# Hybrid SSD and attention layer, mLSTM layer, and feed-forward blocks

A Trainium2 kernel in Tile, and a series of changes to it. Each change is traced through the code, then its result is given.

The kernel runs 512 tokens of 1024 features, held as feature-major tiles of 128 partitions, through a layer that joins SSD heads with an attention, an mLSTM layer, and feed-forward blocks. Most float32 products are made as three F32R matmuls of a high and a low part, with weights streamed as "raw", "hi" and "lo" tiles. `Recorder` first collects every engine call; `order()` then chooses an issue order and `issue` replays the calls, a tile being created when the first call that uses it is issued. Work tiles come from 71 "slot" buffers, small per-token values from "sm" and "keep" tags of 12 buffers each, and matmul results from the "proj" and "work" PSUM tags. Waits between engines follow from the tracked reads and writes of each tile.

## The inputs

The reference program's inputs, by name, type and shape:

~~~text
x: float32 [1, 512, 1024]
norm_w: float32 [2, 2, 1024]
hy_in_w: float32 [1, 1024, 5648]
ssd_conv_w: float32 [1, 4, 1536]
ssd_conv_b: float32 [1, 1536]
ssd_dt_bias: float32 [1, 16]
ssd_a_log: float32 [1, 16]
ssd_d: float32 [1, 16]
ssd_norm_w: float32 [1, 1024]
sb_q_norm_w: float32 [1, 64]
sb_k_norm_w: float32 [1, 64]
hy_out_w: float32 [1, 2048, 1024]
ml_in_w: float32 [1, 1024, 3088]
ml_i_b: float32 [1, 8]
ml_f_b: float32 [1, 8]
ml_norm_w: float32 [1, 1024]
ml_out_w: float32 [1, 1024, 1024]
ffn_up_w: float32 [2, 1024, 5632]
ffn_conv_w: float32 [2, 3, 5632]
ffn_conv_b: float32 [2, 5632]
ffn_down_w: float32 [2, 2816, 1024]
~~~

## The kernel

This version passes the check below. Parts that the changes do not touch are left out, as marked.

~~~python
import heapq
import math
import re
import numpy as np
import concourse.bass as bass
import concourse.tile as tile
from concourse import mybir
F32 = mybir.dt.float32
F32R = mybir.dt.float32r
AF = mybir.ActivationFunctionType
ALU = mybir.AluOpType
AX = mybir.AxisListType
PSUM = bass.MemoryType.PSUM
P = 128
T = 512
NB = 4
KD = 8
EPS = 1e-6
NEG = -1e30
FF = 22
DFF = 2816
def _feat(w):
    k, n = w.shape
    return list(w.reshape(k // P, P, n // P, P).transpose(2, 1, 0, 3))
def _tok(w):
    return list(w.reshape(4, 2, P, -1).transpose(0, 2, 1, 3))
def _units(i):
# ... lines 28 to 30 left out
    qw, kw, vw = hy[:, 2576:3600], hy[:, 3600:4624], hy[:, 4624:5648]
    xbc, z = _feat(hy[:, 1024:2560]), _feat(hy[:, 0:1024])
    wo = i["hy_out_w"][0]
    oa, ob = _feat(wo[:1024]), _feat(wo[1024:])
    for kind, n in [x for _, xs in L0_PLAN for x in xs]:
        if kind == "xbc":
            u.append(xbc[n])
        elif kind == "kqv":
            c = slice(P * n, P * n + P)
            dt = hy[:, 2560:2576] if n == 0 else hy[:, 0:0]
# ... lines 41 to 58 left out
    u += _feat(i["ml_out_w"][0])
    u += _ffn_units(i, 1)
    return u
def _ffn_units(i, l):
    u = []
    up = _feat(i["ffn_up_w"][l])
    for j in range(FF):
        u += [up[j], up[FF + j]]
    dn = i["ffn_down_w"][l]
    parts = [_feat(dn[a:b]) for a, b in DOWN]
    for c in range(8):
        u += [p[c] for p in parts]
    return u
DOWN = [(0, 1024), (1024, 2048), (2048, 2816)]
X = lambda kind, *ns: [(kind, n) for n in ns]
L0_PLAN = [
    (None, X("kqv", 0) + X("xbc", 8, 10, 0, 1, 2, 3)),
    (("ssd", 0), X("xbc", 9, 11, 4)),
    (("ssd", 1), X("xbc", 5, 6, 7) + X("z", 0)),
    (("ssd", 2), X("z", 1) + X("kqv", 1)),
    (("ssd", 3), X("kqv", 2) + X("z", 2, 3)),
    (("att", 0), X("kqv", 3) + X("z", 4)),
    (("att", 1), X("kqv", 4) + X("z", 5)),
    (("att", 2), X("kqv", 5) + X("z", 6)),
    (("att", 3), X("kqv", 6) + X("z", 7)),
    (("att", 4), X("kqv", 7) + X("a", 0)),
    (("att", 5), X("a", 1, 2)),
    (("att", 6), X("a", 3, 4)),
    (("att", 7), X("a", 5, 6, 7)),
]
STEPS = {"ssd": 10, "att": 6, "kqv": 6}
L1_ORDER = [("k", 0), ("q", 0), ("k", 1), ("q", 1), ("v", 0), ("k", 2), ("q", 2), ("k", 3), ("q", 3), ("v", 1)] + [
    ("o", n) for n in range(8)]
def _consts():
    a = np.arange(P)
    ident = np.eye(P)
    tri = (a[:, None] <= a[None, :]).astype(float)
    ones = np.ones((P, P))
    mask_s = np.where(a[None, :] >= a[:, None], 0.0, NEG)
    mask_a = np.where(a[None, :] < a[:, None], 0.0, NEG)
    sel = np.zeros((P, 16))
    sel[a[:16], a[:16]] = 1.0
    sel[32 + a[:16], a[:16]] = 1.0
    scan = np.concatenate([np.zeros((P, 384)), (a[None, :] >= a[:, None]).astype(float)], axis=1)
    return np.concatenate([ident, tri, scan, ones, mask_s, sel, -sel], axis=1).astype(np.float32)
C_ID, C_TRI, C_SCAN, C_ONE, C_MS, C_SEL, C_NSEL, C_N = 0, 128, 256, 768, 896, 1024, 1040, 1056
def _params(i):
    cols, off = [], {}
    def add(name, a):
        off[name] = sum(c.shape[1] for c in cols)
        cols.append(a)
# ... lines 110 to 113 left out
    for t in range(4):
        add(f"cw{t}", col(i["ssd_conv_w"][0, t]))
    add("cb", col(i["ssd_conv_b"][0]))
    add("sn", col(i["ssd_norm_w"][0]))
    add("D", col(np.repeat(i["ssd_d"][0], 64)))
    add("wq", col(np.tile(i["sb_q_norm_w"][0], 2)))
    add("wk", col(np.tile(i["sb_k_norm_w"][0], 2)))
# ... lines 121 to 125 left out
    rows = np.concatenate([i["ssd_dt_bias"][0], i["ssd_a_log"][0], i["ml_i_b"][0], i["ml_f_b"][0]])
    add("rows", np.broadcast_to(rows[None, :], (P, rows.size)))
    return np.ascontiguousarray(np.concatenate(cols, axis=1)), off
class View:
    def __init__(self, base, shape, chain=()):
        self.base, self.shape, self.chain = base, tuple(shape), chain
    def _then(self, shape, method, *args, **kw):
        return View(self.base, shape, self.chain + ((method, args, kw),))
    def __getitem__(self, idx):
        idx = idx if isinstance(idx, tuple) else (idx,)
        shape = []
        for i, d in enumerate(self.shape):
            if i >= len(idx):
                shape.append(d)
            elif isinstance(idx[i], slice):
                shape.append(len(range(*idx[i].indices(d))))
        return self._then(shape, "__getitem__", idx if len(idx) > 1 else idx[0])
    def rearrange(self, pattern, **sizes):
        side = lambda t: [x.strip("()").split() for x in re.findall(r"\([^)]*\)|\S+", t)]
        left, right = (side(t) for t in pattern.split("->"))
        known = dict(sizes)
        for names, d in zip(left, self.shape):
            have = math.prod(known[n] for n in names if n in known)
            for n in names:
                if n not in known:
                    known[n] = d // have
        return self._then([math.prod(known[n] for n in names) for names in right], "rearrange", pattern, **sizes)
    def bitcast(self, dt):
        return self._then(self.shape, "bitcast", dt)
    def unsqueeze(self, i):
        return self._then(self.shape[:i] + (1,) + self.shape[i:], "unsqueeze", i)
    def broadcast_to(self, shape):
        return self._then(shape, "broadcast_to", shape)
    def real(self):
        ap = self.base.real() if isinstance(self.base, VTile) else self.base
        for method, args, kw in self.chain:
            ap = getattr(ap, method)(*args, **kw)
        return ap
class VTile:
    def __init__(self, pool, shape, dt, tag, name, bufs):
        self.pool, self.shape, self.dt, self.tag, self.name, self.bufs = pool, shape, dt, tag, name, bufs
        self.psum = pool.space == PSUM
        self.made = None
    def real(self):
        if self.made is None:
            kw = {"tag": self.tag, "bufs": self.bufs} if self.tag else {}
            self.made = self.pool.real.tile(list(self.shape), self.dt, name=self.name, **kw)
        return self.made
class Pool:
    def __init__(self, real, bufs, space=None):
        self.real, self.bufs, self.space = real, bufs, space
    def tile(self, shape, dt, tag=None, name=None, bufs=None):
        t = VTile(self, tuple(shape), dt, tag, name, bufs or self.bufs)
        return View(t, shape)
# ... lines 180 to 182 left out
    def __init__(self, rec, name):
        self.rec, self.name = rec, name
    def __getattr__(self, method):
        return lambda *args, **kw: self.rec.add(self.name, method, args, kw)
LATENCY = {("scalar", "vector"): 131, ("vector", "scalar"): 128, ("vector", "vector"): 127, ("scalar", "scalar"): 140,
           ("scalar", "tensor"): 270, ("vector", "tensor"): 202, ("tensor", "scalar"): 197, ("tensor", "vector"): 197}
TABLES = {AF.Exp: 1, AF.Tanh: 1, AF.Sigmoid: 2, AF.Silu: 3}
class Recorder:
    def __init__(self):
        self.calls = []
        for e in ("tensor", "vector", "scalar", "gpsimd", "sync"):
            setattr(self, e, Engine(self, e))
    def add(self, engine, method, args, kw):
        c = Call()
        c.engine, c.method, c.args, c.kw, c.i = engine, method, args, kw, len(self.calls)
        views = [a for a in args if isinstance(a, View)] + [a for a in kw.values() if isinstance(a, View)]
        c.outs, c.ins = views[:1], views[1:]
        c.func = next((a for a in args if a in TABLES), None) if method == "activation" else None
        c.cost = self.cost(c)
        self.calls.append(c)
# ... lines 203 to 267 left out
        def offer(c):
            for t in needs.get(c.i, ()):
                key = (t.pool, t.tag)
                f = freed.setdefault(key, [])
                k = turn[t] - t.bufs
                if k >= len(f):
                    waiting.setdefault((key, k), []).append(c)
                    return
                if k >= 0:
                    c.ready = max(c.ready, f[k] + 100)
            heapq.heappush(soon[c.engine], (c.ready, c.i))
# ... lines 279 to 336 left out
    def issue(self, nc):
        for i in self.order():
            c = self.calls[i]
            r = lambda a: a.real() if isinstance(a, View) else a
            getattr(getattr(nc, c.engine), c.method)(*(r(a) for a in c.args), **{k: r(v) for k, v in c.kw.items()})
SAME_TABLE = 60
W_BUFS = 5
RAW_BUFS = 2
SLOTS = 71
SLOT = 520
class Net:
    def __init__(self, tc, pools, xT, w, sizes, pp, off, cc, out, dbg=None):
# ... lines 349 to 358 left out
        c = self.const.tile([P, C_N], F32, name="cc")
        self.cc, self.cc_src = c, View(cc, cc.shape)
        self.pp = self.const.tile([P, pp.shape[1]], F32, name="pp")
        self.pp_src = View(pp, pp.shape)
        self.ccr = r = self.const.tile([P, 3 * P + 32], F32R, name="ccr")
# ... lines 364 to 367 left out
    def name(self, s):
        self.n += 1
        return f"{s}_{self.n}"
    def slot(self, s="s", dt=F32, n=T):
        return self.slots.tile([P, SLOT], dt, tag="slot", name=self.name(s))[:, 0:n]
    def sm(self, s="m", n=64, dt=F32, tag="sm", bufs=None):
        t = self.small.tile([P, 64], dt, tag=tag, name=self.name(s))
        return t[:, 0:n]
    def ps(self, tag="pj"):
        pool = "proj" if tag == "pj" else "work"
        return self.psp.tile([P, T], F32, tag=pool, name=self.name(tag))
    def param(self, name, n=0, w=1):
        o = self.off[name] + n
        return self.pp[:, o : o + w]
    def show(self, name, ap):
        if self.dbg is not None and name in self.dbg:
            d = self.dbg[name]
            self.nc.sync.dma_start(View(d, d.shape), ap)
    def prefetch(self, held=0):
        nc = self.nc
        while self.wi < len(self.sizes) and len(self.wq) + held < W_BUFS:
# ... lines 389 to 392 left out
            raw = self.wp.tile([P, 1024], F32, tag="raw", bufs=RAW_BUFS, name=self.name("raw"))[:, 0:n]
            nc.sync.dma_start(raw, src)
            if n == P:
                hl = self.wp.tile([P, KD, 32], F32R, tag="hl", bufs=1, name=self.name("hl"))
# ... lines 397 to 401 left out
            hi = self.wp.tile([P, 1024], F32R, tag="hi", bufs=W_BUFS, name=self.name("hi"))[:, 0:n]
            lo = self.wp.tile([P, 1024], F32R, tag="lo", bufs=W_BUFS, name=self.name("lo"))[:, 0:n]
# ... lines 404 to 406 left out
    def unit(self, held=0):
        self.prefetch(held)
        u = self.wq.pop(0)
        self.prefetch(held + 1)
        return u
    def mm3(self, ps, a, b, start, stop):
        mm = self.nc.tensor.matmul
        mm(ps, a[0], b[0], start=start, stop=False)
        mm(ps, a[0], b[1], start=False, stop=False)
        mm(ps, a[1], b[0], start=False, stop=stop)
    def split(self, src, s="x", n=T):
        hi, lo = self.slot(s + "h", F32R, n), self.slot(s + "l", F32R, n)
        self.nc.scalar.copy(hi, src)
        self.nc.vector.tensor_tensor(lo, src, hi.bitcast(F32), op=ALU.subtract)
        return hi, lo
    def split_scaled(self, src, scale, s="x", n=T):
        hi, lo = self.slot(s + "h", F32R, n), self.slot(s + "l", F32R, n)
        self.nc.scalar.activation(hi, src, AF.Copy, scale=scale)
        self.nc.vector.scalar_tensor_tensor(lo, src, scale, hi.bitcast(F32), op0=ALU.mult, op1=ALU.subtract)
        return hi, lo
    def transpose(self, out, in_):
        k = in_.shape[0]
        self.nc.tensor.transpose(out, in_, self.ident[0:k, 0:k])
    def feat(self, ps, xs, u=None, start=True, stop=True):
        hi, lo = u or self.unit()
        k = hi.shape[-1] // P
        for j in range(k):
            c = slice(j * P, (j + 1) * P)
            self.mm3(ps, (hi[:, c], lo[:, c]), xs[j], start and j == 0, stop and j == k - 1)
    def tok_block(self, ps, xs, us, tb):
        t = slice(tb * P, (tb + 1) * P)
        n = us[0][0].shape[-1] // 2
        for k in range(KD):
            hi, lo = us[k // 2]
            c = slice((k % 2) * n, (k % 2 + 1) * n)
            self.mm3(ps[:, 0:n], (xs[k][0][:, t], xs[k][1][:, t]), (hi[:, c], lo[:, c]), k == 0, k == KD - 1)
    def rsqrt(self, y, x, n):
        v, I32 = self.nc.vector, mybir.dt.int32
        b, m = self.sm("nb", n), self.sm("nm", n)
        v.tensor_scalar(y.bitcast(I32), x.bitcast(I32), 1, None, op0=ALU.logical_shift_right)
        v.tensor_scalar(y.bitcast(I32), y.bitcast(I32), -1, 0x5F3759DF, op0=ALU.mult, op1=ALU.add)
        v.tensor_scalar(m, x, -0.5, None, op0=ALU.mult)
        for _ in range(3):
            v.tensor_tensor(b, y, y, op=ALU.mult)
            v.tensor_tensor(b, b, m, op=ALU.mult)
            v.scalar_tensor_tensor(y, b, 1.5, y, op0=ALU.add, op1=ALU.mult)
    def sumsq_add(self, acc, src, first):
        if first:
            self.nc.scalar.activation(acc, src, AF.Square)
            return
        sq = self.slot("sq")
        self.nc.scalar.activation(sq, src, AF.Square)
        self.nc.vector.tensor_tensor(acc, acc, sq, op=ALU.add)
    def rstd(self, acc, nfeat):
# ... lines 461 to 463 left out
        for tb in range(NB):
            for j, p in enumerate(parts):
                nc.tensor.matmul(ps[:, 2 * tb : 2 * tb + 2], p[:, tb * P : (tb + 1) * P], self.ones_r[:, 0:2], start=j == 0, stop=j == 1)
        var, r = self.sm("var", 4, tag="keep"), self.sm("rstd", 4, tag="keep")
        nc.vector.tensor_scalar(var, ps[:, 0 : 2 * NB : 2], 1.0 / nfeat, EPS, op0=ALU.mult, op1=ALU.add)
        nc.gpsimd.tensor_tensor(r, var, self.mhalf[:, 0:NB], op=ALU.pow)
        dg = self.slot("dg")
        nc.vector.tensor_tensor(self.v3(dg, NB), self.ident.unsqueeze(1).broadcast_to([P, NB, P]),
                                r.unsqueeze(2).broadcast_to([P, NB, P]), op=ALU.mult)
        pb = self.ps("tt")
        for j, p in enumerate(self.split(dg, "dg")):
            nc.tensor.matmul(pb, self.ones_r, p, start=j == 0, stop=j == 1)
        rb = self.slot("rb")
        nc.scalar.copy(rb, pb)
        return var, r, rb
    def norm(self, h, wname):
        acc = self.slot("acc")
        xs = [self.split_scaled(h[k], self.param(wname, k), "xn") for k in range(KD)]
        for k in range(KD):
            self.sumsq_add(acc, h[k], k == 0)
        var, r, rb = self.rstd(acc, 1024)
        return xs, var, r, rb
    def log1pexp(self, dst, e, n):
        v = self.nc.vector
        t, s, q, a = (self.sm("l", n) for _ in range(4))
        v.tensor_scalar(t, e, 2.0, None, op0=ALU.add)
        v.reciprocal(t, t)
        v.tensor_tensor(s, e, t, op=ALU.mult)
        v.tensor_tensor(q, s, s, op=ALU.mult)
        v.tensor_scalar(a, q, 1.0 / 17, None, op0=ALU.mult)
        for k in (15, 13, 11, 9, 7, 5, 3):
            v.scalar_tensor_tensor(a, a, 1.0 / k, q, op0=ALU.add, op1=ALU.mult)
        v.scalar_tensor_tensor(a, a, 1.0, s, op0=ALU.add, op1=ALU.mult)
        v.tensor_scalar(dst, a, 2.0, None, op0=ALU.mult)
    def gate_proj(self, xs, rb):
        nc = self.nc
        hl, _ = self.unit()
        ps = self.ps()
        for k in range(KD):
            for j in range(2):
                nc.tensor.matmul(ps[0:32, :], hl[:, k, :], xs[k][j], start=(k == 0 and j == 0), stop=(k == KD - 1 and j == 1))
        g = self.slot("g")
        nc.vector.tensor_tensor(g[0:32, :], ps[0:32, :], rb[0:32, :], op=ALU.mult)
        pt = self.ps("tt")
        for tb in range(NB):
            self.transpose(pt[:, tb * 32 : tb * 32 + 32], g[0:32, tb * P : (tb + 1) * P])
        a = self.slot("ga")
        nc.scalar.copy(a[:, 0:P], pt[:, 0:P])
        a3 = a[:, 0:P].rearrange("p (b c) -> p b c", b=NB)
        r = self.sm("gp", 64)
        nc.vector.tensor_tensor(r.rearrange("p (b c) -> p b c", b=NB), a3[:, :, 0:16], a3[:, :, 16:32], op=ALU.add)
        return r
    def v3(self, ap, b):
        return ap.rearrange("p (b c) -> p b c", b=b)
    def keep_causal(self, a):
        a3 = self.v3(a, NB)
        self.nc.gpsimd.affine_select(a3, in_=a3, compare_op=ALU.is_ge, fill=0.0, base=0, pattern=[[0, NB], [1, P]], channel_multiplier=-1)
    def ssd_gates(self, x):
        nc = self.nc
        e, ab, dt, da = self.sm("e"), self.sm("ab"), self.sm("dt", tag="keep"), self.sm("da", tag="keep")
        nc.vector.scalar_tensor_tensor(ab, x, -1.0, x, op0=ALU.mult, op1=ALU.max)
        nc.scalar.activation(e, ab, AF.Exp, scale=-1.0)
        self.log1pexp(dt, e, 64)
        nc.vector.scalar_tensor_tensor(dt, x, 0.0, dt, op0=ALU.max, op1=ALU.add)
        ea = self.sm("ea", 16)
        nc.scalar.activation(ea, self.param("rows", 16, 16), AF.Exp)
        nc.vector.scalar_tensor_tensor(self.v3(da, NB), self.v3(dt, NB), -1.0,
                                       ea.unsqueeze(1).broadcast_to([P, NB, 16]), op0=ALU.mult, op1=ALU.mult)
        ps = self.ps("tt")
        nc.tensor.matmul(ps[:, 0:64], self.tri, da, start=True, stop=True)
        nc.tensor.matmul(ps[:, 64:128], self.ones, da, start=True, stop=True)
        self.pacs, self.eacs, self.cd = (self.sm(s, tag="keep") for s in ("pacs", "eacs", "cd"))
        nc.vector.tensor_copy(self.pacs, ps[:, 0:64])
        nc.scalar.activation(self.eacs, ps[:, 0:64], AF.Exp)
        nc.scalar.activation(self.cd, ps[:, 64:128], AF.Exp)
        de = self.sm("de")
        nc.vector.tensor_tensor(de, ps[:, 64:128], self.pacs, op=ALU.subtract)
        nc.scalar.activation(de, de, AF.Exp)
        self.dt = dt
        self.dtd = self.sm("dtd", tag="keep")
        nc.vector.tensor_tensor(self.dtd, dt, de, op=ALU.mult)
        pf = self.ps("tt")
        for c in range(NB):
            nc.tensor.matmul(pf[0:16, c * P : (c + 1) * P], da[:, c * 16 : c * 16 + 16], self.tri, start=True, stop=True)
        self.acs = self.slot("acs", F32R)
        nc.gpsimd.memset(self.acs.bitcast(F32)[0:64, :], 0.0)
        nc.scalar.copy(self.acs[0:16, :], pf[0:16, :])
        nc.vector.tensor_tensor(self.acs[32:48, :], pf[0:16, :], self.acs[0:16, :].bitcast(F32), op=ALU.subtract)
    def xbc_tile(self, xs, rb, n):
        nc = self.nc
        ps = self.ps()
        self.feat(ps, xs)
        u, c = self.slot("u"), self.slot("c")
        nc.vector.tensor_tensor(u, ps, rb, op=ALU.mult)
        nc.scalar.activation(c, u, AF.Identity, scale=self.param("cw3", n), bias=self.param("cb", n))
        for d in (1, 2, 3):
            nc.vector.scalar_tensor_tensor(c[:, d:T], u[:, 0 : T - d], self.param(f"cw{3 - d}", n), c[:, d:T],
                                           op0=ALU.mult, op1=ALU.add)
        nc.scalar.activation(c, c, AF.Silu)
        return c
    def ssd_bc(self, b, c):
        nc = self.nc
        bs, cs = self.split(b, "b"), self.split(c, "c")
        pt = self.ps("tt")
        for k in range(3):
            self.transpose(pt[:, k * P : (k + 1) * P], b[:, k * P : (k + 1) * P])
        bt = self.split(pt[:, 0:384], "bt", 384)
        pc = self.ps("yy")
        for k in range(NB):
            s = slice(k * P, (k + 1) * P)
            self.mm3(pc[:, s], (bs[0][:, s], bs[1][:, s]), (cs[0][:, s], cs[1][:, s]), True, True)
        cb = self.slot("cb")
        nc.scalar.copy(cb, pc)
        self.keep_causal(cb)
        return cs, bt, cb
    def ssd_quad(self, q, xs, cs, bt, cb):
        nc, v = self.nc, self.nc.vector
        def hs(ap, c0, n, h0, nh):
            return ap.rearrange("p (b c) -> p b c", b=NB)[:, c0 : c0 + n, h0 : h0 + nh].unsqueeze(3).broadcast_to([P, n, nh, 64])
        v4 = lambda ap, nh: ap.rearrange("p (b c d) -> p b c d", c=nh, d=64)
        h0 = 4 * q
        pick = lambda t, c: t[c // 2][:, (c % 2) * 256 : (c % 2) * 256 + 256]
        pick2 = lambda t, c: (pick([x[0] for x in t], c), pick([x[1] for x in t], c))
        xe, xd = [self.slot("xe"), self.slot("xe", n=256)], []
        for k in range(2):
            pt = self.ps("tt")
            for c in range(NB):
                self.transpose(pt[:, c * P : (c + 1) * P], xs[k][:, c * P : (c + 1) * P])
            b, h = self.slot("xd"), h0 + 2 * k
            for j, n in ((0, 2), (1, 1)):
                o = xe[j].rearrange("p (b c d) -> p b c d", c=4, d=64)[:, :, 2 * k : 2 * k + 2, :]
                v.tensor_tensor(o, v4(pt[:, j * 256 : j * 256 + n * P], 2), hs(self.dtd, 2 * j, n, h, 2), op=ALU.mult)
# ... lines 596 to 601 left out
        for c in range(3):
            self.mm3(pick(ps, c), blk(bt, c), pick2(xe, c), True, True)
        st = [self.slot("st"), self.slot("st", n=256)]
        nc.scalar.copy(pick(st, 0), pick(ps, 0))
        for c in (1, 2):
            o = pick(st, c)
            v.tensor_tensor(v4(o, 4), v4(pick(st, c - 1), 4), hs(self.cd, c, 1, h0, 4), op=ALU.mult)
            v.tensor_tensor(o, pick(ps, c), o, op=ALU.add)
        ss = [self.split(st[0], "st"), self.split(st[1], "st", 256)]
        yield
        ps = [self.ps("yy"), self.ps("yy")]
        for c in range(3):
            self.mm3(pick(ps, c), blk(cs, c + 1), pick2(ss, c), True, True)
        yo = [self.slot("yo"), self.slot("yo", n=256)]
        for j, n in ((0, 2), (1, 1)):
            v.tensor_tensor(v4(yo[j], 4), v4(ps[j][:, 0 : n * 256], 4), hs(self.eacs, 2 * j + 1, n, h0, 4), op=ALU.mult)
        yield
        for k in range(2):
            x, d = xs[k], self.split(xd[k], "xd")
            y = self.slot("y")
            for e in range(2):
                h = h0 + 2 * k + e
                pe = self.ps("zz")
                nc.tensor.matmul(pe, self.sel[0:64, h : h + 1].broadcast_to([64, P]), self.acs[0:64, :], start=True, stop=True)
                m = self.slot("E")
                for c in range(NB):
                    nc.scalar.activation(m[:, c * P : (c + 1) * P], pe[:, c * P : (c + 1) * P], AF.Relu, scale=-1.0,
                                         bias=self.pacs[:, c * 16 + h : c * 16 + h + 1])
                nc.scalar.activation(m, m, AF.Exp, scale=-1.0)
                v.tensor_tensor(m, m, cb, op=ALU.mult)
                ms = self.split(m, "M")
                py = self.ps("yy")
                for c in range(NB):
                    f = slice(c * P + e * 64, c * P + e * 64 + 64)
                    self.mm3(py[0:64, c * P : (c + 1) * P], (d[0][:, f], d[1][:, f]), blk(ms, c), True, True)
                nc.scalar.copy(y[e * 64 : e * 64 + 64, :], py[0:64, :])
                yield
            pt = self.ps("tt")
            for c in range(3):
                self.transpose(pt[:, (c + 1) * P : (c + 2) * P], pick(yo, c)[:, k * P : (k + 1) * P])
            v.tensor_tensor(y[:, P:T], pt[:, P:T], y[:, P:T], op=ALU.add)
            v.scalar_tensor_tensor(x, x, self.param("D", 2 * q + k), y, op0=ALU.mult, op1=ALU.add)
            yield
    def z_tile(self, xs, rb, n, y, acc, first):
        nc = self.nc
        ps = self.ps()
        self.feat(ps, xs)
        z, s = self.slot("z"), self.slot("zs")
        nc.vector.tensor_tensor(z, ps, rb, op=ALU.mult)
        nc.scalar.activation(s, z, AF.Sigmoid)
        nc.vector.tensor_tensor(y, z, y, op=ALU.mult)
        nc.vector.tensor_tensor(y, y, s, op=ALU.mult)
        self.sumsq_add(acc, y, first)
    def kqv(self, xs, ev, r, pr, dt=None):
        nc, v = self.nc, self.nc.vector
        us = [self.unit(held=j) for j in range(4)]
# ... lines 658 to 660 left out
        for tb in range(NB):
# ... lines 662 to 666 left out
            if raw:
# ... lines 668 to 670 left out
                v.scalar_tensor_tensor(dt[:, tb * 16 : tb * 16 + 16], both[:, P : P + 16], rt, self.param("rows", 0, 16), op0=ALU.mult, op1=ALU.add)
            nc.scalar.activation(vh[:, b], src, AF.Copy, scale=rt)
            v.scalar_tensor_tensor(vl[:, b], src, rt, vh[:, b].bitcast(F32), op0=ALU.mult, op1=ALU.subtract)
            yield
        ss, f = self.sm("ss", 16), self.sm("f", 16)
        for j in range(2):
            sq = self.slot("sq")
            nc.scalar.activation(sq, st[j], AF.Square)
            v.tensor_reduce(ss[:, 8 * j : 8 * j + 8], self.v3(sq, 8), axis=AX.X, op=ALU.add)
        v.scalar_tensor_tensor(self.v3(ss, NB), self.v3(ss, NB), 1.0 / 64, ev.unsqueeze(2).broadcast_to([P, NB, 4]),
                               op0=ALU.mult, op1=ALU.add)
        self.rsqrt(f, ss, 16)
        for j in range(2):
            v.tensor_tensor(self.v3(st[j], 8), self.v3(st[j], 8), f[:, 8 * j : 8 * j + 8].unsqueeze(2).broadcast_to([P, 8, 64]), op=ALU.mult)
        yield
        pk, pq = self.ps("tt"), self.ps("tt")
# ... lines 687 to 691 left out
        for e in range(2):
# ... lines 693 to 695 left out
            nc.scalar.copy(kh[other], pk[own])
            v.tensor_tensor(kl[own], pk[own], kh[own].bitcast(F32), op=ALU.subtract)
            nc.scalar.activation(q[own], pq[own], AF.Copy, scale=self.wqk[own])
            v.scalar_tensor_tensor(q[other], pq[own], self.wqk[own], q[own].bitcast(F32), op0=ALU.mult, op1=ALU.subtract)
            K.append(kh)
            Q.append(q)
        self.kqv_of[pr] = (K, kl, Q, (vh, vl))
        yield
    def sb_pair(self, pr):
# ... lines 705 to 708 left out
        for e in range(2):
            rows = slice(e * 64, e * 64 + 64)
            py = self.ps("yy")
            for seg in ((0, 1), (2,), (3,)):
# ... lines 713 to 725 left out
                for tb, a, w in spans:
                    b = a + w
                    d = wt[:, b - P : b]
                    nc.gpsimd.affine_select(d, in_=d, compare_op=ALU.is_gt, fill=0.0, base=0, pattern=[[-1, P]], channel_multiplier=1)
                    rev, one = gt[:, a + 1 : b][:, ::-1], self.scan_mask[:, T - w + 1 : T][:, ::-1]
                    nc.vector.tensor_tensor_scan(rev, rev, one, 1.0, op0=ALU.mult, op1=ALU.max)
# ... lines 732 to 744 left out
    def ml_gates(self, xs, rb):
        nc, v = self.nc, self.nc.vector
        x = self.gate_proj(xs, rb)
        x3 = self.v3(x, NB)
        v.tensor_tensor(x3, x3, self.param("rows", 32, 16).unsqueeze(1).broadcast_to([P, NB, 16]), op=ALU.add)
        nc.scalar.activation(x, x, AF.Tanh, scale=1.0 / 15.0)
        v.tensor_scalar(x, x, 15.0, None, op0=ALU.mult)
        k3 = lambda t: t.rearrange("p (b c) -> p b c", b=NB)
        fc, ab, e, lf = (self.sm(s, 32) for s in ("fc", "ab", "e", "lf"))
        v.tensor_scalar(k3(fc), x3[:, :, 8:16], 0.0, None, op0=ALU.min)
        v.scalar_tensor_tensor(k3(ab), x3[:, :, 8:16], -1.0, x3[:, :, 8:16], op0=ALU.mult, op1=ALU.max)
        nc.scalar.activation(e, ab, AF.Exp, scale=-1.0)
        self.log1pexp(lf, e, 32)
        v.tensor_tensor(lf, fc, lf, op=ALU.subtract)
        ps = self.ps("tt")
        nc.tensor.matmul(ps[:, 0:32], self.tri, lf, start=True, stop=True)
        for c in range(NB):
            nc.tensor.matmul(ps[0:8, 32 + c : 33 + c], lf[:, c * 8 : c * 8 + 8], self.ones[:, 0:1], start=True, stop=True)
        b, g = self.sm("b", 32), self.sm("g", 4)
        v.tensor_copy(b, ps[:, 0:32])
        v.tensor_copy(g[0:8, :], ps[0:8, 32:36])
        d = self.sm("d", 32, tag="keep")
        v.tensor_tensor(k3(d), x3[:, :, 0:8], k3(b), op=ALU.subtract)
        pd = self.ps("tt")
        for c in range(NB):
            self.transpose(pd[0:8, c * P : (c + 1) * P], d[:, c * 8 : c * 8 + 8])
        M, mp = self.slot("M"), self.sm("mp", 8)
        dT = self.slot("dT")
        nc.scalar.copy(dT[0:8, :], pd[0:8, :])
        v.memset(mp[0:8, 0:1], 0.0)
        for c in range(NB):
# ... lines 776 to 778 left out
            if c < 3:
                v.tensor_tensor(mp[0:8, c + 1 : c + 2], g[0:8, c : c + 1], mp[0:8, 4 + c : 5 + c], op=ALU.add)
        self.mhl = self.slot("mhl", F32R)
        nc.gpsimd.memset(self.mhl.bitcast(F32)[0:64, :], 0.0)
        nc.scalar.copy(self.mhl[0:8, :], M[0:8, :])
        v.tensor_tensor(self.mhl[32:40, :], M[0:8, :], self.mhl[0:8, :].bitcast(F32), op=ALU.subtract)
        dg = self.sm("dg", 64)
        v.tensor_tensor(dg[0:8, :].rearrange("p (b c) -> p b c", b=8), self.ident[0:8, 0:8].unsqueeze(1).broadcast_to([8, 8, 8]),
                        mp[0:8, 0:8].unsqueeze(2).broadcast_to([8, 8, 8]), op=ALU.mult)
        pm = self.ps("tt")
        for c in range(NB):
            self.transpose(pm[:, c * 8 : c * 8 + 8], M[0:8, c * P : (c + 1) * P])
        nc.tensor.matmul(pm[:, 64:128], self.ones[0:8, :], dg[0:8, :], start=True, stop=True)
        mb = self.sm("mb", 64)
        v.tensor_copy(mb, pm[:, 64:128])
        self.wint, self.emt, self.eend, self.aold = (self.sm(s, 32, tag="keep") for s in ("wint", "emt", "eend", "aold"))
        v.tensor_tensor(self.wint, mb[:, 0:32], pm[:, 0:32], op=ALU.subtract)
        v.tensor_tensor(self.emt, b, pm[:, 0:32], op=ALU.add)
        v.tensor_tensor(self.eend, d, mb[:, 32:64], op=ALU.subtract)
        v.tensor_tensor(self.aold, mb[:, 0:32], mb[:, 32:64], op=ALU.subtract)
        for t, s in ((self.wint, 1.0), (self.emt, -1.0), (self.eend, 1.0), (self.aold, 1.0)):
            nc.scalar.activation(t, t, AF.Exp, scale=s)
        self.nd = self.sm("nd", 32, tag="keep")
        v.tensor_scalar(self.nd, d, -1.0, None, op0=ALU.mult)
    def ml_k(self, xs, rb, n):
        ps = self.ps()
        self.feat(ps, xs)
        k = self.slot("k")
        self.nc.vector.tensor_tensor(k, ps, rb, op=ALU.mult)
        self.mk[n] = (k, self.split(k, "k"))
    def ml_q(self, xs, rb, n):
        ps = self.ps()
        self.feat(ps, xs)
        q = self.slot("q")
        self.nc.vector.scalar_tensor_tensor(q, ps, 0.125, rb, op0=ALU.mult, op1=ALU.mult)
        self.mq[n] = self.split(q, "q")
    def ml_v(self, xs, r, half):
        nc = self.nc
        us = [self.unit(held=j) for j in range(4)]
        self.mv[half] = []
        for tb in range(NB):
            ps = self.ps()
            self.tok_block(ps, xs, us, tb)
            hi, lo = self.slot("vh", F32R, SLOT), self.slot("vl", F32R, SLOT)
            h3, l3, p3 = self.v3(hi, 4), self.v3(lo, 4), self.v3(ps, 4)
            rt = r[:, tb : tb + 1]
            nc.gpsimd.memset(h3[:, :, 128:129].bitcast(F32), 1.0)
            nc.gpsimd.memset(h3[:, :, 129:130].bitcast(F32), 0.0)
            nc.gpsimd.memset(l3[:, :, 128:130].bitcast(F32), 0.0)
            nc.scalar.activation(h3[:, :, 0:128], p3, AF.Copy, scale=rt)
            nc.vector.scalar_tensor_tensor(l3[:, :, 0:128], p3, rt, h3[:, :, 0:128].bitcast(F32), op0=ALU.mult, op1=ALU.subtract)
            self.mv[half].append((h3, l3))
            yield
    def ml_core(self, half):
        nc, v = self.nc, self.nc.vector
        V = self.mv[half]
        hc = lambda ap, c, n=4: ap[:, c * 8 + half * 4 : c * 8 + half * 4 + n]
        sws = []
        for hh in range(4):
            h = half * 4 + hh
            pr, rows = h // 2, slice((h % 2) * 64, (h % 2) * 64 + 64)
            (_, kk), qq = self.mk[pr], self.mq[pr]
            pe = self.ps("zz")
            nc.tensor.matmul(pe, self.nsel[0:64, h : h + 1].broadcast_to([64, P]), self.mhl[0:64, :], start=True, stop=True)
            E = self.slot("E")
            for c in range(NB):
                nc.scalar.activation(E[:, c * P : (c + 1) * P], pe[:, c * P : (c + 1) * P], AF.Relu, scale=-1.0,
                                     bias=self.nd[:, c * 8 + h : c * 8 + h + 1])
            nc.scalar.activation(E, E, AF.Exp, scale=-1.0)
            self.keep_causal(E)
            px = self.ps("yy")
            for c in range(NB):
                s = slice(c * P, (c + 1) * P)
                self.mm3(px[:, s], (kk[0][rows, s], kk[1][rows, s]), (qq[0][rows, s], qq[1][rows, s]), True, True)
            v.tensor_tensor(E, px, E, op=ALU.mult)
            sws.append(self.split(E, "sw"))
            yield
        kws = []
        for c in range(3):
            pt = self.ps("tt")
            for k in range(2):
                self.transpose(pt[:, k * P : (k + 1) * P], self.mk[half * 2 + k][0][:, c * P : (c + 1) * P])
            a = self.slot("kw", n=256)
            v.tensor_tensor(self.v3(a, 4), self.v3(pt[:, 0:256], 4), hc(self.eend, c).unsqueeze(2).broadcast_to([P, 4, 64]), op=ALU.mult)
            kws.append(self.split(a, "kw", 256))
        yield
        C, Cs = None, None
        outs = []
        for c in range(NB):
            s = slice(c * P, (c + 1) * P)
            num = self.slot("num", n=SLOT)
            n3 = self.v3(num, 4)
            for par in range(2):
                heads = (par, par + 2)
                pi = self.ps("yy")
                for j, hh in enumerate(heads):
                    self.mm3(pi[:, j * 130 : j * 130 + 130], (sws[hh][0][:, s], sws[hh][1][:, s]), (V[c][0][:, hh], V[c][1][:, hh]), True, True)
                nc.scalar.copy(n3[:, par::2, :], self.v3(pi[:, 0:260], 2))
                if c > 0:
                    po = self.ps("zz")
                    rows = slice(par * 64, par * 64 + 64)
                    for j, hh in enumerate(heads):
                        qq = self.mq[half * 2 + j]
                        self.mm3(po[:, j * 130 : j * 130 + 130], (qq[0][rows, s], qq[1][rows, s]),
                                 (Cs[0][rows, j * 130 : j * 130 + 130], Cs[1][rows, j * 130 : j * 130 + 130]), True, True)
                    for j, hh in enumerate(heads):
                        v.scalar_tensor_tensor(n3[:, hh, :], po[:, j * 130 : j * 130 + 130], hc(self.wint, c)[:, hh : hh + 1],
                                               n3[:, hh, :], op0=ALU.mult, op1=ALU.add)
            if c < 3:
                new = self.slot("C", n=260)
                for j in range(2):
                    pst = self.ps("yy")
                    vv = lambda x: x[:, 2 * j : 2 * j + 2, :].rearrange("p a b -> p (a b)")
                    kc = slice(j * P, (j + 1) * P)
                    self.mm3(pst[:, 0:260], (kws[c][0][:, kc], kws[c][1][:, kc]), (vv(V[c][0]), vv(V[c][1])), True, True)
                    for par in range(2):
                        rows = slice(par * 64, par * 64 + 64)
# ... lines 896 to 902 left out
                C = new
                Cs = self.split(C, "C", 260)
            r, ss, f = self.sm("r", 4), self.sm("ss", 4), self.sm("f", 4)
            v.scalar_tensor_tensor(r, n3[:, :, 128], -1.0, n3[:, :, 128], op0=ALU.mult, op1=ALU.max)
            v.tensor_tensor(r, r, hc(self.emt, c), op=ALU.max)
            v.reciprocal(r, r)
            sq = self.slot("sq")
            nc.scalar.activation(self.v3(sq, 4), n3[:, :, 0:128], AF.Square)
            v.tensor_reduce(ss, self.v3(sq, 4), axis=AX.X, op=ALU.add)
            v.tensor_tensor(ss, ss, r, op=ALU.mult)
            v.tensor_tensor(ss, ss, r, op=ALU.mult)
            v.tensor_scalar(ss, ss, 1.0 / 128, EPS, op0=ALU.mult, op1=ALU.add)
            nc.gpsimd.tensor_tensor(f, ss, self.mhalf[:, 0:4], op=ALU.pow)
            v.tensor_tensor(f, f, r, op=ALU.mult)
            hm = self.slot("hm")
            v.tensor_tensor(self.v3(hm, 4), n3[:, :, 0:128], f.unsqueeze(2).broadcast_to([P, 4, P]), op=ALU.mult)
            outs.append(hm)
            yield
        self.hm[half] = outs
    def ml_o(self, xs, rb, n):
        nc = self.nc
        ps = self.ps()
        self.feat(ps, xs)
        o = self.slot("o")
        nc.vector.tensor_tensor(o, ps, rb, op=ALU.mult)
        nc.scalar.activation(o, o, AF.Sigmoid)
        self.so[n] = o
    def ml_y(self, h):
        nc = self.nc
        half, hh = h // 4, h % 4
        pt = self.ps("tt")
        for c in range(NB):
            self.transpose(pt[:, c * P : (c + 1) * P], self.hm[half][c][:, hh * P : (hh + 1) * P])
        y = self.so[h]
        nc.vector.scalar_tensor_tensor(y, pt, self.param("mn", h), y, op0=ALU.mult, op1=ALU.mult)
        return self.split(y, "my")
# ... lines 939 to 968 left out
    def load_x(self, a=0, b=KD):
        h = []
        for k in range(a, b):
            t = self.slot("h")
            self.nc.sync.dma_start(t, self.xT[k])
            h.append(t)
        return h
    def run(self):
        nc = self.nc
        self.mhalf = self.const.tile([P, 8], F32, name="mhalf")
# ... lines 979 to 986 left out
        self.wqk = self.const.tile([P, 1], F32, name="wqk")
# ... lines 988 to 1027 left out
        def items(xs):
            for x in xs:
                yield from item(*x)
# ... lines 1031 to 1072 left out
def drain(g):
    for _ in g:
        pass
def weave(a, na, b, nb):
    ia = ib = 0
    while a is not None or b is not None:
        if a is not None and (b is None or ia * nb <= ib * na):
            ia += 1
            if next(a, "end") == "end":
                a = None
        else:
            ib += 1
            if next(b, "end") == "end":
                b = None
def build(tc, xT, w, sizes, pp, off, cc, out, dbg=None):
    with tc.tile_pool(name="const", bufs=1) as const, tc.tile_pool(name="wp", bufs=1) as wp, \
            tc.tile_pool(name="slots", bufs=SLOTS) as slots, tc.tile_pool(name="small", bufs=12) as small, \
            tc.tile_pool(name="psp", bufs=4, space=PSUM) as psp:
        pools = Pool(const, 1), Pool(wp, 1), Pool(slots, SLOTS), Pool(small, 12), Pool(psp, 4, PSUM)
        net = Net(tc, pools, xT, w, sizes, pp, off, cc, out, dbg)
        net.run()
        with tc.manual_schedule():
            net.nc.issue(tc.nc)
        return net.nc
def prepare(inputs):
    i = {k: np.asarray(v) for k, v in inputs.items()}
    units = _units(i)
    sizes = [u.size // P for u in units]
    w = np.concatenate([u.reshape(-1) for u in units])
    pp, off = _params(i)
    xT = np.ascontiguousarray(i["x"][0].T).reshape(KD, P, T)
    return {"xT": xT, "w": w, "pp": pp, "cc": _consts()}, sizes, off
def kernel(**inputs):
    import concourse.bacc as bacc
    from concourse.bass_utils import run_bass_kernel_spmd
    arrays, sizes, off = prepare(inputs)
    nc = bacc.Bacc("TRN2", target_bir_lowering=False, num_devices=1)
    aps = {k: nc.dram_tensor(f"in_{k}", a.shape, F32, kind="ExternalInput").ap() for k, a in arrays.items()}
    out = nc.dram_tensor("out_h", (KD, P, T), F32, kind="ExternalOutput").ap()
    with tile.TileContext(nc) as tc:
        build(tc, aps["xT"], aps["w"], sizes, aps["pp"], off, aps["cc"], out)
    res = run_bass_kernel_spmd(nc, [{f"in_{k}": a for k, a in arrays.items()}], core_ids=[0])
    got = np.asarray(res.results[0]["out_h"])
    return np.ascontiguousarray(got.reshape(KD * P, T).T)[None]
~~~

## The check

Each version is built for the chip and then run in the instruction-level simulator with its race detector on. The run must end, and the outputs must be finite and agree with the reference within bounds. A version can fail by a data race (a PSUM bank conflict among them), a semaphore race, a deadlock, NaN or inf, wrong values, a read of memory that it has not written, or a refusal by the build. The simulator fills memory that was never written with NaN and refuses most reads of bytes that still belong to an earlier tile. Tile gives a tile its slot at its first write; tiles of one tag take their slots in the order in which the code first writes them, while other ready work may be reordered; a deadlock over slots is found when the kernel is built.

## Change 1, to the kernel above

~~~diff
--- before.py
+++ after.py
@@ -574,7 +574,6 @@
             self.mm3(pc[:, s], (bs[0][:, s], bs[1][:, s]), (cs[0][:, s], cs[1][:, s]), True, True)
         cb = self.slot("cb")
         nc.scalar.copy(cb, pc)
-        self.keep_causal(cb)
         return cs, bt, cb
     def ssd_quad(self, q, xs, cs, bt, cb):
         nc, v = self.nc, self.nc.vector
~~~

The change removes the call `self.keep_causal(cb)` from `ssd_bc`, so `cb` is returned as `nc.scalar.copy(cb, pc)` writes it. Two things are to be checked: whether the product of `m` and `cb` in `ssd_quad` is zero wherever the key position is later than the query position, and whether every column of `cb` that `ssd_quad` reads has been written by that copy.

In `ssd_quad`, `self.sel[0:64, h : h + 1]` adds rows h and 32 + h of `self.acs`, so every partition j of `pe` holds the cumulative sum at query i. The tile `da` is minus `dt`, a softplus, times `ea`, a positive Exp, so these sums never rise. For a key j later than i, `self.pacs` at j is at most the sum at i, the Relu returns 0, and `AF.Exp` with `scale=-1.0` returns 1.

So `m` is 1 there, and `v.tensor_tensor(m, m, cb, op=ALU.mult)` leaves the bare product of B and C. The matmuls into `py` contract over all 128 key partitions, so the first query of a block takes in 127 later keys. The product is not zero.

Four `mm3` groups fill `pc[:, s]` for columns 0 to 511, and `nc.scalar.copy(cb, pc)` writes all 512 columns of `cb`. Every column is written, so what reaches `y` is built from written numbers and is wrong in value.

Verdict: it gives wrong values.

Result: the version gave wrong values.

~~~text
output 0 (1, 512, 1024): relative error 9.089e-01 (under 2e-2 is asked for); farthest at (0, 14, 52): -14.728116989135742 for 11.783071517944336
~~~

## Change 2, to the kernel above

~~~diff
--- before.py
+++ after.py
@@ -532,12 +532,12 @@
         ps = self.ps("tt")
         nc.tensor.matmul(ps[:, 0:64], self.tri, da, start=True, stop=True)
         nc.tensor.matmul(ps[:, 64:128], self.ones, da, start=True, stop=True)
-        self.pacs, self.eacs, self.cd = (self.sm(s, tag="keep") for s in ("pacs", "eacs", "cd"))
-        nc.vector.tensor_copy(self.pacs, ps[:, 0:64])
+        self.nacs, self.eacs, self.cd = (self.sm(s, tag="keep") for s in ("nacs", "eacs", "cd"))
+        nc.vector.tensor_scalar(self.nacs, ps[:, 0:64], -1.0, None, op0=ALU.mult)
         nc.scalar.activation(self.eacs, ps[:, 0:64], AF.Exp)
         nc.scalar.activation(self.cd, ps[:, 64:128], AF.Exp)
         de = self.sm("de")
-        nc.vector.tensor_tensor(de, ps[:, 64:128], self.pacs, op=ALU.subtract)
+        nc.vector.tensor_tensor(de, ps[:, 64:128], self.nacs, op=ALU.add)
         nc.scalar.activation(de, de, AF.Exp)
         self.dt = dt
         self.dtd = self.sm("dtd", tag="keep")
@@ -574,7 +574,6 @@
             self.mm3(pc[:, s], (bs[0][:, s], bs[1][:, s]), (cs[0][:, s], cs[1][:, s]), True, True)
         cb = self.slot("cb")
         nc.scalar.copy(cb, pc)
-        self.keep_causal(cb)
         return cs, bt, cb
     def ssd_quad(self, q, xs, cs, bt, cb):
         nc, v = self.nc, self.nc.vector
@@ -622,12 +621,12 @@
             for e in range(2):
                 h = h0 + 2 * k + e
                 pe = self.ps("zz")
-                nc.tensor.matmul(pe, self.sel[0:64, h : h + 1].broadcast_to([64, P]), self.acs[0:64, :], start=True, stop=True)
+                nc.tensor.matmul(pe, self.sel[0:64, h : h + 1].broadcast_to([64, P]), self.acs[0:64, :], start=True, stop=False)
+                nc.tensor.matmul(self.v3(pe, NB), self.ident_r, self.mask_s.unsqueeze(1).broadcast_to([P, NB, P]), start=False, stop=True)
                 m = self.slot("E")
                 for c in range(NB):
-                    nc.scalar.activation(m[:, c * P : (c + 1) * P], pe[:, c * P : (c + 1) * P], AF.Relu, scale=-1.0,
-                                         bias=self.pacs[:, c * 16 + h : c * 16 + h + 1])
-                nc.scalar.activation(m, m, AF.Exp, scale=-1.0)
+                    nc.scalar.activation(m[:, c * P : (c + 1) * P], pe[:, c * P : (c + 1) * P], AF.Exp,
+                                         bias=self.nacs[:, c * 16 + h : c * 16 + h + 1])
                 v.tensor_tensor(m, m, cb, op=ALU.mult)
                 ms = self.split(m, "M")
                 py = self.ps("yy")
@@ -798,8 +797,7 @@
         v.tensor_tensor(self.aold, mb[:, 0:32], mb[:, 32:64], op=ALU.subtract)
         for t, s in ((self.wint, 1.0), (self.emt, -1.0), (self.eend, 1.0), (self.aold, 1.0)):
             nc.scalar.activation(t, t, AF.Exp, scale=s)
-        self.nd = self.sm("nd", 32, tag="keep")
-        v.tensor_scalar(self.nd, d, -1.0, None, op0=ALU.mult)
+        self.d = d
     def ml_k(self, xs, rb, n):
         ps = self.ps()
         self.feat(ps, xs)
@@ -839,13 +837,12 @@
             pr, rows = h // 2, slice((h % 2) * 64, (h % 2) * 64 + 64)
             (_, kk), qq = self.mk[pr], self.mq[pr]
             pe = self.ps("zz")
-            nc.tensor.matmul(pe, self.nsel[0:64, h : h + 1].broadcast_to([64, P]), self.mhl[0:64, :], start=True, stop=True)
+            nc.tensor.matmul(pe, self.nsel[0:64, h : h + 1].broadcast_to([64, P]), self.mhl[0:64, :], start=True, stop=False)
+            nc.tensor.matmul(self.v3(pe, NB), self.ident_r, self.mask_s.unsqueeze(1).broadcast_to([P, NB, P]), start=False, stop=True)
             E = self.slot("E")
             for c in range(NB):
-                nc.scalar.activation(E[:, c * P : (c + 1) * P], pe[:, c * P : (c + 1) * P], AF.Relu, scale=-1.0,
-                                     bias=self.nd[:, c * 8 + h : c * 8 + h + 1])
-            nc.scalar.activation(E, E, AF.Exp, scale=-1.0)
-            self.keep_causal(E)
+                nc.scalar.activation(E[:, c * P : (c + 1) * P], pe[:, c * P : (c + 1) * P], AF.Exp,
+                                     bias=self.d[:, c * 8 + h : c * 8 + h + 1])
             px = self.ps("yy")
             for c in range(NB):
                 s = slice(c * P, (c + 1) * P)
~~~

The change adds `mask_s` to `pe` by a second matmul, replaces the Relu and Exp pair by one Exp biased by `nacs` or `d`, and drops both `keep_causal` calls. Two things are to be checked: whether `pe` holds the masked sum in every block before Exp reads it, and whether `d` keeps its "keep" slot until the last read in `ml_core` without blocking later tiles.

The `sel` or `nsel` matmul, with `start=True`, writes 128 partitions by 512 columns of `pe`. The `ident_r` matmul covers the same columns as 4 blocks of 128 with `start=False`. The Trainium skill's page "PSUM — Partial Sum Buffer" has such a matmul add where the bit is set, so the mask is added everywhere. The Exp calls read `pe` and wait on both writes.

`mask_s` is 0 for query ≥ key and −1e30 otherwise, where Exp gives 0. Kept SSD arguments are differences of non-rising sums, at most 0, so the Relu changed nothing there. In `ml_core` they are d_j − M_i; the factor exp(−M_i) is also in `wint` and `emt` and divides out through `r`.

Tag "keep" has 12 buffers. `ml_gates` now takes five, `d`, `wint`, `emt`, `eend` and `aold`; with `var` and `r` of a norm that is seven. `d` lives to the Exp where `nd` was last read, so as many stay live as with `nd`. A later "keep" tile waits only on reads earlier in the code.

Verdict: it passes the check.

Result: the version passed the check.

## Change 3, on top of change 2

~~~diff
--- before.py
+++ after.py
@@ -515,9 +515,6 @@
         return r
     def v3(self, ap, b):
         return ap.rearrange("p (b c) -> p b c", b=b)
-    def keep_causal(self, a):
-        a3 = self.v3(a, NB)
-        self.nc.gpsimd.affine_select(a3, in_=a3, compare_op=ALU.is_ge, fill=0.0, base=0, pattern=[[0, NB], [1, P]], channel_multiplier=-1)
     def ssd_gates(self, x):
         nc = self.nc
         e, ab, dt, da = self.sm("e"), self.sm("ab"), self.sm("dt", tag="keep"), self.sm("da", tag="keep")
@@ -837,8 +834,7 @@
             pr, rows = h // 2, slice((h % 2) * 64, (h % 2) * 64 + 64)
             (_, kk), qq = self.mk[pr], self.mq[pr]
             pe = self.ps("zz")
-            nc.tensor.matmul(pe, self.nsel[0:64, h : h + 1].broadcast_to([64, P]), self.mhl[0:64, :], start=True, stop=False)
-            nc.tensor.matmul(self.v3(pe, NB), self.ident_r, self.mask_s.unsqueeze(1).broadcast_to([P, NB, P]), start=False, stop=True)
+            nc.tensor.matmul(pe, self.nsel[0:64, h : h + 1].broadcast_to([64, P]), self.mhl[0:64, :], start=True, stop=True)
             E = self.slot("E")
             for c in range(NB):
                 nc.scalar.activation(E[:, c * P : (c + 1) * P], pe[:, c * P : (c + 1) * P], AF.Exp,
~~~

The change deletes the method `keep_causal` and, in `ml_core`, the matmul that adds `mask_s` to `pe`, closing the group at the `nsel` matmul. Two things are to be checked: whether no call of `keep_causal` remains in the kernel, and whether `E` is finite and contributes zero wherever the key position is later than the query position.

The kernel above calls the method as `self.keep_causal(cb)` in `ssd_bc` and `self.keep_causal(E)` in `ml_core`; the version it starts from took out both. `sb_pair` masks with its own `affine_select` under `ALU.is_gt`. Deleting the method takes nothing from these places.

In `ml_core`, `E` has keys on partitions and queries on columns. The one matmul left writes −M_i into all 128 partitions and 512 columns of `pe`, and Exp adds `self.d`, so `E` is exp(d_j − M_i) whether key j is earlier or later than query i. No step between `pe` and `E` now compares the two positions. Since `lf` is at most 0 and Tanh holds the input gate within 15, a later key's d is at most 30 below an earlier one's in its block. Where M_i is at least d_i, d_j − M_i is at most 30 plus the sum of −`lf` between the two, so `E` is finite as long as the forget gates keep that below what Exp can hold in float32.

The product with `px` keeps these entries, and the `pi` matmuls contract over all 128 keys. The first query of a block adds 127 later keys to its sum, and to column 128, the normaliser. Everything read was written; the values are wrong.

Verdict: it gives wrong values.

Result: the version gave wrong values.

~~~text
output 0 (1, 512, 1024): relative error 8.384e-01 (under 2e-2 is asked for); farthest at (0, 40, 754): 9.426321983337402 for -18.917787551879883
~~~
